# A change to a kernel

A Trainium2 kernel in raw Bass. Each change is traced through the code before it is run; then its result is given, and at the end why.

## The inputs

From the reference program:

~~~python
D_MODEL = 1024
BATCH = 1
SEQ = 512
DEPTH = 2
CONF_WIDTH = 512
CONF_KERNEL = 31
SC_WIDTH = 512
SC_KERNEL = 3
MLA_HEADS = 8
QK_NOPE = 64
QK_ROPE = 32
V_HEAD = 64
Q_LORA = 384
KV_LORA = 256
MLA_WIDTH = MLA_HEADS * V_HEAD
ROPE_THETA = 10000.0
Q_BLOCK = 128
N_BRANCH = 3
LN_EPS = 1e-5
RMS_EPS = 1e-6
DEEPNORM_ALPHA = (2 * DEPTH) ** 0.25
DEEPNORM_BETA = (8 * DEPTH) ** -0.25
ADA_SCALE = 0.5
IN_SIZES = (2 * CONF_WIDTH, CONF_WIDTH, 3 * SC_WIDTH, SC_WIDTH, Q_LORA, KV_LORA, QK_ROPE, MLA_WIDTH, N_BRANCH * D_MODEL)
D_IN = 2 * CONF_WIDTH + CONF_WIDTH + 3 * SC_WIDTH + SC_WIDTH + Q_LORA + KV_LORA + QK_ROPE + MLA_WIDTH + N_BRANCH * D_MODEL
CTX_LEN = 256
GRID_W = 64
N_MIXERS = 2
EXPAND = 2
D_INNER = EXPAND * D_MODEL
MLSTM_HEADS = 4
MLSTM_HEAD_DIM = D_INNER // MLSTM_HEADS
CHUNK = 64
CONV_K = 3
FOURIER_GROUPS = 8
FOURIER_GROUP_DIM = D_INNER // FOURIER_GROUPS
N_MLSTM_LAYERS = (DEPTH + 1) // 2
N_FOURIER_LAYERS = DEPTH // 2
EPS = 1e-6
H = MLSTM_HEADS
def setup_inputs(seed=0):
    out = dict(first_inputs(seed))
    for name, value in second_inputs(seed + 1).items():
        if name != "x":
            out[name + "_2"] = value
    return out
def setup_inputs(seed=0):
    import zlib
    import numpy as np
    out = dict(_drawn_inputs(seed))
    spreads = {}
    factors = {'b_ada': 8.0,
     'conv_a_w': 2.808,
     'conv_a_b': 8.0,
     'ln_a_g': 8.0,
     'ln_a_b': 8.0,
     'q_norm_g': 8.0,
     'kv_norm_g': 8.0,
     'w_uq': 8.0,
     'w_ukv': 4.372,
     'w_c_out': 4.558,
     'm_conv_b_2': 3.446,
     'm_b_i_2': 8.0}
    for name, (base, spread) in spreads.items():
        noise = np.random.default_rng([zlib.crc32(name.encode()), seed]).standard_normal(out[name].shape)
        drawn = base * np.exp(spread * noise) if base else spread * noise
        out[name] = __import__('jax').numpy.asarray(drawn.astype(out[name].dtype))
    for name, factor in factors.items():
        out[name] = (out[name] * factor).astype(out[name].dtype)
    return out
~~~

## The kernel

This version passes the check below. Parts that the changes do not touch are left out, as marked.

~~~python
from contextlib import ExitStack
import numpy as np
import concourse.bass as bass
from concourse import mybir
F32 = mybir.dt.float32
F32R = mybir.dt.float32r
I32 = mybir.dt.int32
ACT = mybir.ActivationFunctionType
ALU = mybir.AluOpType
AX = mybir.AxisListType.X
D = 1024
KT = D // 128
S = 512
L1 = 2
# ... lines 15 to 22 left out
SM_SCALE = (NOPE + ROPE) ** -0.5
# ... lines 24 to 37 left out
RING = 3
# ... lines 39 to 42 left out
PER_LAYER = 87
# ... lines 44 to 80 left out
def program(nc, io, known):
    ctx = ExitStack()
    with ctx:
        base = (nc.sbuf_base + 63) // 64 * 64
        names = [0]
        def at(offset, shape, dtype=F32):
# ... lines 87 to 91 left out
        R_H, R_U, R_W = 0, 16 * KB, 48 * KB
        R_ADA, R_L, R_B = 84 * KB, 92 * KB, 122 * KB
        R_T, R_Q, R_V, R_C = 138 * KB, 148 * KB, 180 * KB, 196 * KB
        T = 2 * KB
        x = at(R_H, [128, KT, S])
        uH, uL = at(R_U, [128, KT, S], F32R), at(R_U + 16 * KB, [128, KT, S], F32R)
# ... lines 98 to 114 left out
        q_lat, kv_lat = at(R_L, [128, 3, S]), at(R_L + 3 * T, [128, 2, S])
# ... lines 116 to 122 left out
        x_old = at(R_B, [128, KT, S])
        tmp = [at(R_T + T * i, [128, S]) for i in range(5)]
        b_pad = at(R_L + 9 * T, [128, TAPS_B - 1 + S])
        qf, kf = at(R_Q, [128, HEADS, S]), at(R_Q + 16 * KB, [128, HEADS, S])
        mH, mL = at(R_Q, [128, KT, S], F32R), at(R_Q + 16 * KB, [128, KT, S], F32R)
        sq_t = (tmp[0], tmp[1], tmp[4])
# ... lines 129 to 134 stand in the diff
        rope = at(R_C, [128, S])
        ident, mask, ones = (at(R_C + T + 512 * i, [128, 128]) for i in range(3))
        vec = at(R_C + 2 * T, [128, NVEC])
# ... lines 138 to 147 left out
        rs, eps_x, spare = at(o_small + 224, [128, 4]), at(o_small + 256, [128, 1]), at(o_small + 288, [128, 1])
# ... lines 149 to 156 left out
        banks = [ctx.enter_context(nc.psum_tensor(f"bank{i}", [128, 512], F32)) for i in range(8)]
        x_park = nc.dram_tensor("x_park", [KT, 128, S], F32, kind="Internal").ap()
        pe_done, act_done, dve_done = sem("pe_done"), sem("act_done"), sem("dve_done")
        weights_hi, weights_lo = sem("weights_hi"), sem("weights_lo")
        raw_landed = [sem(f"raw_landed{i}") for i in range(RING)]
        ada_landed = [sem(f"ada_landed{i}") for i in range(ADA_RING)]
        shift_landed, scale_landed = ([[sem(f"{n}_landed{g}{half}") for half in range(2)] for g in range(4)] for n in ("shift", "scale"))
# ... lines 164 to 240 left out
        for h in range(MH):
# ... lines 242 to 246 left out
            elif more:
# ... lines 248 to 263 left out
        def X_BANK(h, c): return (PAIR_A, PAIR_B, PAIR_C, PAIR_A)[c] if h == 0 else PAIR_B if (h, c) == (1, 1) else PAIR_C
        V_BANK = (6, 7, 2, 3, 6, 7)
        W_BANK = (0, 1, 6, 7)
# ... lines 267 to 272 stand in the diff
        P, A, Dn = cp.when, ca.when, cd.when
        def V(name, l=0, j=0, n=1):
            return vec[:, VEC[name, l] + j:VEC[name, l] + j + n]
        block = ctx.enter_context(nc.Block())
        def B_QL(l): return PER_LAYER * l
        def B_KVL(l): return PER_LAYER * l + 3
# ... lines 279 to 286 left out
        def B_O(l): return PER_LAYER * l + 79
# ... lines 288 to 309 left out
        def _(sp):
            def first_block(b):
                sp.dma_start(raw_of(b)[:], io["blocks"][b]).then_inc(own_landed if b in own_raw else raw_landed[b % RING], 16)
            def first_shift(g, half):
                tiles = io["w_ada"][8 * (g // 2) + 4 * half:8 * (g // 2) + 4 * half + 4].rearrange("t p c -> p t c")
                sp.dma_start(ada_first[g][SHIFT][half][:], tiles[:, :, W_ADA * (g % 2):W_ADA * (g % 2 + 1)]).then_inc(shift_landed[g][half], 16)
            def first_x(j):
                sp.dma_start(x[:, j, :], io["x"][j]).then_inc(x_landed[j], 16)
            def first_scale(g, half):
                tiles = io["w_ada"][16 + 8 * (g // 2) + 4 * half:16 + 8 * (g // 2) + 4 * half + 4].rearrange("t p c -> p t c")
                sp.dma_start(ada_first[g][SCALE][half][:], tiles[:, :, W_ADA * (g % 2):W_ADA * (g % 2 + 1)]).then_inc(scale_landed[g][half], 16)
# ... lines 321 to 377 left out
        def _(pool):
# ... lines 379 to 392 left out
            def key_rope_low(b):
                pool.wait_ge(weights_hi, b + 1)
                high, raw = (w[:].rearrange("p (t c) -> p t c", c=128) for w in (hi_of(b), raw_of(b)))
                for t in (0, KT // 2):
                    tiles = slice(t, t + KT // 2)
# ... lines 398 to 440 left out
        def _(act):
            split = [0]
            def split_to(n):
                while split[0] < min(n, NBLOCKS):
                    b = split[0]
                    if b in own_raw:
                        act.wait_ge(own_landed, 16)
                    elif b % RING == 0 and b:
                        act.wait_ge(raw_landed[0], 16 * (b // RING))
                    else:
                        act.wait_ge(raw_landed[b % RING], 16 * (b // RING + 1))
                    if b - RING in GATE_BLOCKS:
                        act.wait_ge(dve_done, Dn("gate_w", GATE_BLOCKS[b - RING]))
                    elif b >= 2 * RING:
                        act.wait_ge(pe_done, P("block", b - (2 * RING if b < 3 * RING else RING)))
                    if b in UKV_BLOCKS:
                        act.activation(w_hi[b % RING][:].rearrange("p (t h c) -> p t h c", t=2, h=HEADS),
                                       by_head(w_raw[b % RING]).rearrange("p h t c -> p t h c"), ACT.Copy).then_inc(weights_hi, 1)
                    else:
                        act.activation(hi_of(b)[:], raw_of(b)[:], ACT.Copy).then_inc(weights_hi, 1)
                    split[0] += 1
            def first_scale(half):
                tiles = io["w_ada"][16 + 4 * half:16 + 4 * half + 4].rearrange("t p c -> p t c")
                act.dma_start(ada_first[0][SCALE][half][:], tiles[:, :, 0:W_ADA]).then_inc(scale_landed[0][half], 16)
# ... lines 465 to 475 left out
            act.activation(c_t[:], c_in[:], ACT.Tanh, scale=0.5).then_inc(act_done, a("c_tanh"))
# ... lines 477 to 482 left out
            def root_ahead():
                act.activation(spare[:], eps_rms[:], ACT.Sqrt).then_inc(act_done, a())
            def layer_out(l, j):
                act.wait_ge(dve_done, Dn(l, "x_norm", j))
                act.activation(x[:, j, :], x[:, j, :], ACT.Identity, bias=V("ln_b", l, j)).then_inc(act_done, a(l, "y", j))
            def u_high(l, j):
# ... lines 489 to 491 left out
                act.activation(uH[:, j, :], tmp[U_TMP[j % 3]][:], ACT.Identity, bias=scale1[:, 1, j:j + 1]).then_inc(act_done, a(l, "uH", j))
            def norm_squares(tiles, js, cols, label, tmp=tmp, ready=None):
                for j in js:
# ... lines 495 to 499 left out
                    act.activation(tmp[j % n][:, 0:cols], tiles[:, j, :], ACT.Square).then_inc(act_done, a(*label, "sq", j))
            def summed_square(label, ring, j, ready):
# ... lines 502 to 505 left out
                act.activation(ring[j % n][:], x[:, j, :], ACT.Square).then_inc(act_done, a(*label, "sq", j))
            def norm_std(cols, n, label, tmp=tmp, bank=3):
# ... lines 508 to 510 left out
                act.activation(tmp[2][:, 0:cols], banks[bank][:, 0:cols], ACT.Sqrt, bias=eps_rms[:], scale=1.0 / (128 * n))\
                    .then_inc(act_done, a(*label, "std"))
            def norm_high(hi, j, cols, shift, label, tmp=tmp):
                act.wait_ge(dve_done, Dn(*label, "scaled", j))
                act.activation(hi[:, j, :], tmp[3 + j % 2][:, 0:cols], ACT.Identity, bias=shift).then_inc(act_done, a(*label, "uH", j))
            def x_source(l, i): return io["x"][i] if l == 0 else x_park[i]
# ... lines 517 to 525 stand in the diff
                    act.activation(dst, bank, func, **kw).then_inc(act_done, a(*label))
                    if step is not None:
                        split_to(step + 1 + RING)
                def square(dst, src, label, j, free):
                    if free is not None:
                        act.wait_ge(pe_done, P(*free))
# ... lines 532 to 549 stand in the diff
                    root_ahead()
                    split_to(2 * RING + 1)
# ... lines 552 to 558 stand in the diff
                for j in range(3):
# ... lines 560 to 565 stand in the diff
                act.activation(tmp[4][64:128, :], banks[7][0:64, :], ACT.Copy).then_inc(act_done, a(l, "k_rope_low"))
# ... lines 567 to 572 stand in the diff
                        for j in range(2):
                            act.wait_ge(dve_done, Dn(l, "kn", j))
                            act.activation(knH[:, j, :], kv_lat[:, j, :], ACT.Copy).then_inc(act_done, a(l, "knH", j))
                for h in range(HEADS):
# ... lines 577 to 579 left out
                    if h == 3:
                        split_to(B_UQ(l) + RING + 3)
                for t in range(4):
                    evac(v_tok[:, t, :], banks[KV_BANK[t % 2]][:], (l, "v", t), None)
                split_to(B_UKV(l) + 2 + RING)
                unit, scored = [0], [0]
                def exp_unit():
# ... lines 587 to 595 left out
                    act.activation(prob[:, u % 2, 0:n], banks[3 + u % 2][:, 0:n], ACT.Exp, bias=nb[:, u % 2:u % 2 + 1],
                                   scale=SM_SCALE, accum_out=rs[:, u % 4:u % 4 + 1]).then_inc(act_done, a(l, "exp", u))
                def scale_unit(u):
                    n = (UNITS[u][0] + 1) * 128
                    act.wait_ge(dve_done, Dn(l, "rsum", u))
                    act.activation(prob[:, u % 2, 0:n], prob[:, u % 2, 0:n], ACT.Copy, scale=ri[:, u % 2:u % 2 + 1]).then_inc(act_done, a(l, "scaled", u))
# ... lines 602 to 632 left out
                for j in range(NA):
                    def mid(j=j):
# ... lines 635 to 637 left out
                        act.activation(tmp[j % 2][:], banks[0][:], ACT.Tanh, scale=0.5).then_inc(act_done, a(l, "a2", j))
# ... lines 639 to 645 left out
                for j in range(NA):
                    for k, name in enumerate(("xb", "gc", "gb", "bg")):
                        def mid(j=j, k=k, name=name):
# ... lines 649 to 653 left out
                            if name == "bg":
# ... lines 655 to 658 left out
                                act.activation(tmp[0][:], banks[k % 2][:], ACT.Tanh, scale=0.5).then_inc(act_done, a(l, "bg", j))
# ... lines 660 to 663 left out
                for j in range(NA):
                    def mid(j=j):
# ... lines 666 to 670 left out
                        act.activation(tmp[0][:], banks[j % 2][:], ACT.Tanh, scale=0.5).then_inc(act_done, a(l, "ag", j))
                        split_to(B_AG(l) + j + 1 + RING)
                    units(24 + j, mid)
                for j in range(NA):
                    def mid(j=j):
                        act.wait_ge(pe_done, P(l, "cg", j))
                        act.wait_ge(dve_done, Dn(l, "csilu", j - 1) if j else Dn(l, "ag", NA - 1))
                        act.activation(tmp[0][:], banks[j % 2][:], ACT.Tanh, scale=0.5).then_inc(act_done, a(l, "cg", j))
# ... lines 679 to 683 left out
                def c_high(j):
# ... lines 685 to 687 left out
                    act.activation(cH[:, j, :], c_silu[:, j, :], ACT.Copy, scale=0.5).then_inc(act_done, a(l, "cH", j))
                def merge_gate(j, k):
# ... lines 690 to 693 left out
                    else:
                        act.wait_ge(dve_done, Dn(l, "mL", j - 2))
# ... lines 696 to 699 left out
                for j in range(NA):
                    act.wait_ge(dve_done, Dn(l, "a_cent", j))
                    act.activation(a_sq_t[j], a_acc[:, j, :], ACT.Square).then_inc(act_done, a(l, "a_sq", j))
                o_pair(15)
                act.wait_ge(pe_done, P(l, "a_sq", NA - 1))
                act.activation(tmp[2][:, 0:128], banks[3][:, 0:128], ACT.Sqrt, bias=eps_ln[:], scale=1.0 / WA).then_inc(act_done, a(l, "a_std"))
# ... lines 706 to 709 left out
                for j in range(NA):
# ... lines 711 to 716 left out
                    act.activation(tmp[j % 2][:], a_acc[:, j, :], ACT.Tanh, scale=0.5).then_inc(act_done, a(l, "a_tanh", j))
                merge_gate(0, 2)
                for j in range(NA):
                    act.wait_ge(dve_done, Dn(l, "a_out", j))
                    act.activation(aH[:, j, :], a_acc[:, j, :], ACT.Copy, scale=0.25).then_inc(act_done, a(l, "aH", j))
# ... lines 722 to 727 left out
                for q in range(4):
                    for n in range(6 if q else 0):
                        merge_gate(2 * q + n // 3, n % 3)
                        if l == L1 - 1 and q == 1:
# ... lines 732 to 734 left out
                    for n in range(6):
                        act.wait_ge(pe_done, P(l, "yb", 2 * q + n // 3, n % 3))
                        split_to(B_Y(l) + 9 * q + 6 + (n + 1) // 2 + RING)
                        if n >= 4:
                            c = n - 4
# ... lines 740 to 746 stand in the diff
                        act.wait_ge(pe_done, P(l, "yb", KT - 1, 2))
                        for i in range(KT // 2, KT):
                            act.dma_start(x_old[:, i, :], x_source(l, i)).then_inc(x_back, 16)
                    if l < L1 - 1:
                        continue
# ... lines 752 to 758 left out
                        norm_std(CTX, KT, ("nc",), ctx_tmp, 4)
                    if j in (5, 6):
# ... lines 761 to 767 stand in the diff
                        act.wait_ge(pe_done, P(l, "x_sq", j - 3))
                    act.activation(sq_t[j % 3][:], x[:, j, :], ACT.Square).then_inc(act_done, a(l, "x_sq", j))
                if l == L1 - 1:
                    for i in CONTEXT_PART[7]:
                        norm_high(cH2, i, CTX, ada[:, 3, i:i + 1], ("nc",), ctx_tmp)
                act.wait_ge(pe_done, P(l, "x_sq", KT - 1))
                act.activation(tmp[2][:, 0:128], banks[3][:, 0:128], ACT.Sqrt, bias=eps_x[:], scale=1.0 / D).then_inc(act_done, a(l, "x_std"))
            for j in range(KT):
                act.wait_ge(dve_done, Dn(L1 - 1, "x_norm", j))
                if j >= 3:
                    act.wait_ge(pe_done, P("n0", "sq", j - 3))
                act.activation(sq_t[j % 3][:], x[:, j, :], ACT.Square, bias=V("ln_b", L1 - 1, j)).then_inc(act_done, a("n0", "sq", j))
            norm_std(S, KT, ("n0",), bank=5)
            split_to(AB["gates", 0] + 1 + RING)
            for j in range(KT // 2):
                layer_out(L1 - 1, j)
            for j in range(KT):
                norm_high(uH, j, S, ada[:, 2, j:j + 1], ("n0",))
                if j + KT // 2 < KT:
                    layer_out(L1 - 1, j + KT // 2)
# ... lines 788 to 870 left out
            for h in range(MH):
# ... lines 872 to 906 left out
                for e in range(NC):
                    act.wait_ge(pe_done, P("k", h, e))
                    latents, context = KEY_BANK[e % 2]
                    act.activation(kH[:, e, CTX:], banks[latents][:], ACT.Copy, scale=DH ** -0.5).then_inc(act_done, a("kH", h, e))
                    act.activation(kH[:, e, 0:CTX], banks[context][:, 0:CTX], ACT.Copy, scale=DH ** -0.5).then_inc(act_done, a("kcH", h, e))
# ... lines 912 to 939 left out
                for i in range(4):
                    score_out(h, i)
                    if i == 0:
# ... lines 943 to 945 left out
                        act.activation(g_e[0:8, :], g_e[0:8, :], ACT.Ln, bias=ones[0:8, 0:1]).then_inc(act_done, a("g_ln"))
# ... lines 947 to 949 left out
            act.activation(m_cols[:, :, 2:4, :], m_cols[:, :, 2:4, :], ACT.Exp, scale=-1.0).then_inc(act_done, a("guard"))
# ... lines 951 to 955 left out
            for h in range(MH):
# ... lines 957 to 962 left out
                def weights_dir(i):
# ... lines 964 to 966 left out
                    for k in range(2):
                        bias = m_cols[:, i, k, 4 * k + h:4 * k + h + 1]
                        act.activation(w_dir[:, k, d0:d1], w_dir[:, k, d0:d1], ACT.Exp, bias=bias).then_inc(act_done, a())
# ... lines 970 to 1060 left out
            def fz_evac(g):
# ... lines 1062 to 1064 left out
                act.activation(f_b[:], banks[5][:, 0:HP], ACT.Copy, scale=V("not_first")).then_inc(act_done, a("f_b", g))
                if g + 1 == FG:
                    half_out()
                for c in range(2):
# ... lines 1069 to 1073 left out
                    act.activation(f_s[c][:], banks[c][:], ACT.Tanh, scale=0.5).then_inc(act_done, a("fz", g, c))
                    split_to(B_FZ(g) + c + 1 + RING)
            def fy_high(g):
                for c in range(2):
# ... lines 1078 to 1081 left out
                    act.activation(fyH[:, 2 * g + c, :], f_s[c][:], ACT.Copy, scale=0.5).then_inc(act_done, a("fyH", g, c))
            def half_out():
                act.wait_ge(dve_done, Dn("half_y"))
                act.activation(half_yH[:], half_t[:], ACT.Copy, scale=0.5).then_inc(act_done, a("half_yH"))
# ... lines 1086 to 1110 left out
        def _(dve):
            def wd(*label):
                dve.wait_ge(dve_done, Dn(*label) if label else cd.n)
            def wa(*label):
                dve.wait_ge(act_done, A(*label))
            def wp(*label):
                dve.wait_ge(pe_done, P(*label))
# ... lines 1118 to 1121 left out
            def low_of(scale, dst, src, hi, *label):
                dve.scalar_tensor_tensor(dst, src, scale, hi.bitcast(F32), ALU.mult, ALU.subtract).then_inc(dve_done, d(*label))
            dve.memset(ones[:], 1.0).then_inc(dve_done, d())
            dve.memset(eps_ln[:], LN_EPS).then_inc(dve_done, d())
            dve.memset(eps_x[:], LN_EPS / ALPHA ** 2).then_inc(dve_done, d())
# ... lines 1127 to 1138 left out
            def ada_folded(row, bias, first, n, slot):
                for m in range(4):
                    part, at = slice(32 * m, 32 * (m + 1)), 16 * slot
                    dve.tensor_tensor(ada[part, row, first:first + n], banks[7][part, at + m:at + 4 * n:4],
                                      V("b_ada", bias, first, n)[part, :], ALU.add).then_inc(dve_done, d())
# ... lines 1144 to 1197 left out
            def first_out(g):
# ... lines 1199 to 1201 left out
                shift, scale = (banks[7][:, at:at + 64:32] for at in (128, 192))
                dve.tensor_tensor(ada[:, 0, 2 * g:2 * g + 2], shift, V("b_ada", 0, 2 * g, 2), ALU.add).then_inc(dve_done, d())
                dve.tensor_tensor(scale1[:, 0, 2 * g:2 * g + 2], scale, scale1[:, 1, 2 * g:2 * g + 2], ALU.add).then_inc(dve_done, d("first_out", g))
# ... lines 1205 to 1229 left out
            def norm_recip(cols, label, tmp=tmp):
                wa(*label, "std")
                if cols == S:
                    dve.reciprocal(tmp[2][:, 0:S // 4], tmp[2][:, 0:S // 4]).then_inc(dve_done, d(*label, "rstd"))
                    wp(*label, "spread")
                    return
                dve.reciprocal(tmp[2][:, 0:cols], tmp[2][:, 0:cols]).then_inc(dve_done, d())
                wd()
            def norm_parts(tiles, hi, lo, js, cols, shift, label, tmp=tmp, ready=None, rstd=None):
                def low_part(j):
                    wa(*label, "uH", j)
                    dve.scalar_tensor_tensor(lo[:, j, :], tmp[3 + j % 2][:, 0:cols], shift(j), hi[:, j, :].bitcast(F32),
                                             ALU.add, ALU.subtract).then_inc(dve_done, d(*label, "uL", j))
                for j in js:
                    if j >= 2:
                        wd(*label, "uL", j - 2)
                    if ready:
                        wa(*ready(j))
                    dve.scalar_tensor_tensor(tmp[3 + j % 2][:, 0:cols], tiles[:, j, :], scale1[:, 1, j:j + 1],
                                             rstd[:] if rstd else tmp[2][:, 0:cols], ALU.mult, ALU.mult).then_inc(dve_done, d(*label, "scaled", j))
                    if j > js[0]:
                        low_part(j - 1)
# ... lines 1252 to 1257 stand in the diff
                gate = ada[:, l, 2 * KT:3 * KT]
                wd()
                dve.tensor_scalar(gate, gate, 1.0 / ALPHA, None, ALU.mult).then_inc(dve_done, d())
# ... lines 1261 to 1279 left out
            def spread_gates(h):
                b = AB["gates", h]
                dve.wait_ge(weights_lo, b + 1)
                if h >= 2:
                    wp("gate_k", h - 2, NC - 1)
# ... lines 1285 to 1292 left out
            for l in range(L1):
                if l == 0:
# ... lines 1295 to 1299 left out
                    fold_table()
                    scaled_vectors()
                    wa("rope_sin")
# ... lines 1303 to 1308 stand in the diff
                            .then_inc(dve_done, d(l, "u", j))
                    if j:
# ... lines 1311 to 1316 stand in the diff
                products(B_QL(l) + 3)
                wa(l, "q_std")
                dve.reciprocal(tmp[2][:, 0:128], tmp[2][:, 0:128]).then_inc(dve_done, d(l, "q", "rstd"))
                wp(l, "q", "spread")
                for j in range(3):
                    dve.scalar_tensor_tensor(q_lat[:, j, :], q_lat[:, j, :], V("q_norm_g", l, j), banks[2][:],
                                             ALU.mult, ALU.mult).then_inc(dve_done, d(l, "qn", j))
                for j in range(3):
                    wa(l, "qnH", j)
                    low(qnL[:, j, :], q_lat[:, j, :], qnH[:, j, :], l, "qnL", j)
# ... lines 1327 to 1340 left out
                dve.reciprocal(tmp[0][:], tmp[0][:]).then_inc(dve_done, d())
# ... lines 1342 to 1380 left out
                def row_recip(u):
# ... lines 1382 to 1384 left out
                    dve.reciprocal(ri[:, u % 2:u % 2 + 1], rs[:, u % 4:u % 4 + 1]).then_inc(dve_done, d(l, "rsum", u))
# ... lines 1386 to 1473 left out
                dve.reciprocal(tmp[2][:, 0:128], tmp[2][:, 0:128]).then_inc(dve_done, d(l, "a", "rstd"))
# ... lines 1475 to 1488 left out
                for j in range(KT):
# ... lines 1490 to 1498 left out
                    for jj in (j - 1, j):
                        c = 3 * (jj % 2)
                        for k in range(3):
# ... lines 1502 to 1504 left out
                            wp(l, "yb", jj, k)
# ... lines 1506 to 1516 left out
                if l + 1 < L1:
                    gate_over_alpha(0)
# ... lines 1519 to 1532 stand in the diff
                        norm_scales(3, 0)
                        norm_recip(CTX, ("nc",), ctx_tmp)
                    if l == L1 - 1 and j == 1:
# ... lines 1536 to 1541 stand in the diff
                        .then_inc(dve_done, d(l, "x_cent", j))
                if l == L1 - 1:
                    context_parts(CONTEXT_PART[7])
                wa(l, "x_std")
                dve.reciprocal(tmp[2][:, 0:128], tmp[2][:, 0:128]).then_inc(dve_done, d(l, "x", "rstd"))
                if l == L1 - 1:
                    frames()
                wp(l, "x", "spread")
            for j in range(KT):
                x_norm(L1 - 1, j)
# ... lines 1552 to 1554 left out
            norm_parts(x, uH, uL, range(KT), S, lambda j: ada[:, 2, j:j + 1], ("n0",), ready=lambda j: (L1 - 1, "y", j), rstd=banks[5])
            def conv(h, c, first=0, last=12):
                w = lambda k: V("m_conv_w", 0, 9 * (NC * h + c) + k)
                bias = V("m_conv_b", 0, NC * h + c)
# ... lines 1559 to 1572 left out
                for out, src, k in order[first:last]:
                    if out is line and k == 3 or out is grid and k == 0:
                        dve.tensor_scalar(out, src, w(k), bias, ALU.mult, ALU.add).then_inc(dve_done, d())
# ... lines 1576 to 1688 left out
            def weigh(h, i):
# ... lines 1690 to 1705 left out
                dve.reciprocal(den[:, 0:2], den[:, 0:2]).then_inc(dve_done, d())
# ... lines 1707 to 1877 left out
        def _(pe):
# ... lines 1879 to 1885 left out
            def chunk(out, tiles, label, ends=(), middle=None):
                for n, (b, s, xh, xl) in enumerate(tiles):
                    if n == len(tiles) // 2 and middle:
                        middle()
                    if n == 0 or b != tiles[n - 1][0]:
                        pe.wait_ge(weights_lo, b + 1)
                    wh, wl = w_at(b, s)
                    mm = product(out, wh, wl, xh, xl, n == 0, n == len(tiles) - 1)
                    if b in ends and n + 1 < len(tiles) and tiles[n + 1][0] != b:
                        mm.then_inc(pe_done, p("block", b))
                mm.then_inc(pe_done, p(*label))
                if tiles[-1][0] in ends:
                    cp.also("block", tiles[-1][0])
                for b in ends:
                    if b in [PER_LAYER * l + ADA_FOLD for l in range(L1)]:
                        fold_quarters(b // PER_LAYER)
            def u_chunk(bank, b, label, middle=None):
                chunk(bank[:], [(b, k, uH[:, k, :], uL[:, k, :]) for k in range(KT)], label, (b,), middle)
# ... lines 1904 to 1914 left out
            def first_chunks(out, b, labels, ready, xh=uH, xl=uL):
                for k in range(KT):
                    pe.wait_ge(dve_done, ready(k))
                    for n, bank in enumerate(out):
                        if k == 0:
                            pe.wait_ge(weights_lo, b + n + 1)
                        wh, wl = w_at(b + n, k)
                        mm = product(bank[:], wh, wl, xh[:, k, :], xl[:, k, :], k == 0, k == KT - 1)
                        if k == KT - 1:
                            mm.then_inc(pe_done, p(*labels[n]))
                            cp.also("block", b + n)
            def first_four(banks, labels):
                def step(k, n):
                    pe.wait_ge(dve_done, Dn(0, "uL", k))
# ... lines 1929 to 1959 left out
            def sum_rows(bank, tile, n, j, label):
                pe.matmul(bank[:], ones[:], tile, start=(j == 0), stop=(j == n - 1)).then_inc(pe_done, p(*label))
            def sum_quarters(bank, tile, first, last, label):
                for j in range(4):
                    mm = pe.matmul(bank[32 * j:32 * j + 32, 0:128], ones[:, 0:32], tile[:, 128 * j:128 * (j + 1)], start=first, stop=last)
                mm.then_inc(pe_done, p(*label))
            def spread(bank, quarters, label):
                pe.wait_ge(dve_done, Dn(*label, "rstd"))
# ... lines 1968 to 1971 left out
                mm.then_inc(pe_done, p(*label, "spread"))
# ... lines 1973 to 1975 left out
            def context_tile(c, middle=None):
                b = AB["x", 0, c]
                pe.wait_ge(dve_done, Dn("nc", "uL", KT - 1))
# ... lines 1979 to 2018 left out
            for l in range(L1):
                if l:
                    keep_busy(5, 1)
                    spread(banks[6], tmp[2], (l - 1, "x"))
# ... lines 2023 to 2030 stand in the diff
                    u_chunk(banks[6], B_KVL(l) + 1, (l, "kv_lat", 1))
                for j in range(3):
# ... lines 2033 to 2038 stand in the diff
                for j in range(2):
                    pe.wait_ge(act_done, A(l, "kv_lat_sq", j))
                    if j == 0:
                        pe.wait_ge(dve_done, Dn(l, "qn", 2))
                    sum_rows(banks[2], tmp[j % 2][:], 2, j, (l, "kv_sq", j))
# ... lines 2044 to 2049 left out
                for h in range(1, HEADS):
# ... lines 2051 to 2053 left out
                    tiles = [(B_UQ(l) + (3 * h + k) // 8, (3 * h + k) % 8, qnH[:, k, :], qnL[:, k, :]) for k in range(3)]
                    ends = [B_UQ(l) + i for i in range(3) if 3 * h <= 8 * i + 7 < 3 * h + 3]
                    chunk(banks[Q_BANK[h % 4]][:], tiles, (l, "q", h), ends)
# ... lines 2057 to 2172 left out
                for j in range(NA):
# ... lines 2174 to 2176 left out
                    sum_quarters(banks[3], a_sq_t[j], j == 0, j == NA - 1, (l, "a_sq", j))
                merge(0, 1, lambda: spread(banks[3], tmp[2], (l, "a")))
                for q in range(4):
# ... lines 2180 to 2183 left out
                    for c in range(2):
                        jj = 2 * q + c
                        for k in range(3):
# ... lines 2187 to 2193 left out
                            if n >= 5:
                                pe.wait_ge(dve_done, Dn(l, "gy", *divmod(n - 5, 3)))
                            b, half = B_Y(l) + 9 * q + 6 + (3 * c + k) // 2, (3 * c + k) % 2
# ... lines 2197 to 2209 stand in the diff
                sum_rows(banks[6], x[:, KT - 1, :], 2, 1, (l, "x_mean"))
                for j in range(KT):
                    pe.wait_ge(act_done, A(l, "x_sq", j))
                    sum_quarters(banks[3], sq_t[j % 3], j == 0, j == KT - 1, (l, "x_sq", j))
            def pair(b, slots, lat, con, bank_pair, label, free, end, middle=None):
# ... lines 2215 to 2218 left out
                for n, s in enumerate(slots):
                    if n == len(slots) // 2 and middle:
                        middle()
# ... lines 2222 to 2237 left out
            def start_gates():
                pe.wait_ge(dve_done, Dn("gate_zero"))
                pe.wait_ge(dve_done, Dn(L1 - 1, "x_norm", KT - 1))
# ... lines 2241 to 2288 left out
            for k in range(KT):
                pe.wait_ge(dve_done, Dn("n0", "uL", k))
# ... lines 2291 to 2605 left out
def second_blocks(g):
# ... lines 2607 to 2625 left out
    wo = tiles_of(g["m_w_out_2"][0])
# ... lines 2627 to 2678 left out
def kernel(**inputs):
# ... lines 2680 to 2682 left out
    def build(known):
        nc = bacc.Bacc("TRN2", target_bir_lowering=False, num_devices=1)
        io = {n: nc.dram_tensor(n, a.shape, mybir.dt.from_np(a.dtype), kind="ExternalInput").ap() for n, a in arrays.items()}
        io["out"] = nc.dram_tensor("out", (KT, 128, S), F32, kind="ExternalOutput").ap()
# ... lines 2687 to 2691 left out
~~~

## The check

Each version is built for the chip and then run in the instruction-level simulator with its race detector on. The run must end, and the outputs must be finite and agree with the reference within bounds. A version can fail by a data race, a semaphore race, a deadlock, NaN or inf, wrong values, a read of memory that it has not written, or a refusal by the build. The simulator fills memory that was never written with NaN and refuses most reads of bytes that still belong to an earlier tile.

## Change 1, to the kernel above

~~~diff
--- before.py
+++ after.py
@@ -129,6 +129,7 @@
         v_tok = at(R_V, [128, 4, HEADS * VH])
         prob, prob_t = at(R_V + 8 * KB, [128, 2, S]), at(R_V + 12 * KB, [128, 2, S])
         cH, cL = at(R_V, [128, NA, S], F32R), at(R_V + 8 * KB, [128, NA, S], F32R)
+        x_sq_t = (tmp[0][:], tmp[1][:], tmp[4][:], tmp[2][:], prob[:, 0, :], prob[:, 1, :])
         a_sq_t = (tmp[0][:], tmp[1][:], tmp[2][:], prob[:, 0, :])
         c_silu = at(R_L + 9 * T, [128, NA, S])
         a_gate, o_t = at(R_H, [128, NA, S]), at(R_H + 8 * KB, [128, NA, S])
@@ -267,6 +268,8 @@
         GQ, GK = 0, NC
         GATE_BLOCKS = {AB["gates", h]: h for h in range(MH)}
         OUT_BANK = (7, 2)
+        OFFSET = {4: (0, 1, 5), 5: (2, 3, 6), 6: (7,)}
+        SQUARES = (4, 0, 1, 5, 2, 3, 6, 7)
         CONTEXT_PART = {5: range(4), 6: range(4, 6), 7: range(6, KT)}
         cp, ca, cd = (Count(known and known[i]) for i in range(3))
         p, a, d = cp.mark, ca.mark, cd.mark
@@ -517,9 +520,9 @@
             for l in range(L1):
                 for j in range(KT if l else 0):
                     u_high(l, j)
-                def park_layer(l):
+                def park_layer(l, js):
                     act.wait_ge(act_done, A(l, "y", KT - 1))
-                    for j in range(KT):
+                    for j in js:
                         act.dma_start(x_park[j], x[:, j, :]).then_inc(x_parked, 16)
                 def evac(dst, bank, label, step, func=ACT.Copy, **kw):
                     act.wait_ge(pe_done, P(*label))
@@ -532,18 +535,14 @@
                     act.wait_ge(act_done, A(l, label, j))
                     act.activation(dst, src, ACT.Square).then_inc(act_done, a(l, label + "_sq", j))
                 for j in range(3):
-                    made_ahead = l and j == 1
-                    evac(q_lat[:, j, :], banks[(0, 1, 4)[j]][:], (l, "q_lat", j), B_QL(l) + j if l and j != 1 else None)
-                    if made_ahead:
-                        for i in range(KT):
-                            layer_out(l - 1, i)
-                        split_to(B_QL(l) + j + 1 + RING)
+                    evac(q_lat[:, j, :], banks[(0, 1, 4)[j]][:], (l, "q_lat", j), None)
                 if l == 0:
                     evac(kv_lat[:, 0, :], banks[3][:], (l, "kv_lat", 0), None)
                 for j in range(3):
                     square(tmp[U_TMP[j]][:], q_lat[:, j, :], "q_lat", j, None)
                 if l:
-                    evac(kv_lat[:, 0, :], banks[3][:], (l, "kv_lat", 0), B_KVL(l))
+                    split_to(B_QL(l) + 2 + RING)
+                    evac(kv_lat[:, 0, :], banks[3][:], (l, "kv_lat", 0), None)
                 else:
                     act.wait_ge(dve_done, Dn("rope_angle"))
                     act.activation(rope[64:128, :], tmp[4][64:128, :], ACT.Sin).then_inc(act_done, a("rope_sin"))
@@ -552,7 +551,9 @@
                 act.wait_ge(pe_done, P(l, "q_sq", 2))
                 act.activation(tmp[2][:, 0:128], banks[2][:, 0:128], ACT.Sqrt, bias=eps_rms[:], scale=1.0 / QL).then_inc(act_done, a(l, "q_std"))
                 if l:
-                    park_layer(l - 1)
+                    split_to(B_KVL(l) + 1 + RING)
+                    for i in range(KT):
+                        layer_out(l - 1, i)
                 evac(kv_lat[:, 1, :], banks[6][:], (l, "kv_lat", 1), None)
                 for j in range(2):
                     square(tmp[j % 2][:], kv_lat[:, j, :], "kv_lat", j, None)
@@ -560,6 +561,8 @@
                     act.wait_ge(dve_done, Dn(l, "qn", j))
                     act.activation(qnH[:, j, :], q_lat[:, j, :], ACT.Copy).then_inc(act_done, a(l, "qnH", j))
                 split_to(B_KVL(l) + 2 + RING)
+                if l:
+                    park_layer(l - 1, range(3))
                 act.wait_ge(pe_done, P(l, "kv_sq", 1))
                 act.activation(tmp[0][:], banks[2][:], ACT.Sqrt, bias=eps_rms[:], scale=1.0 / KVL).then_inc(act_done, a(l, "kv_std"))
                 act.wait_ge(pe_done, P(l, "k_rope"))
@@ -567,6 +570,8 @@
                 split_to(B_KR(l) + 1 + RING)
                 for h in range(HEADS):
                     evac(qf[0:NOPE, h, :], banks[Q_BANK[h % 4]][0:NOPE, :], (l, "q", h), None)
+                    if l and h < KT - 3:
+                        park_layer(l - 1, (3 + h,))
                     if h in (2, 4):
                         split_to(B_UQ(l) + RING + h // 2)
                     if h == 3:
@@ -740,7 +745,20 @@
                             j = 2 * q + c
                             act.wait_ge(dve_done, Dn(l, "m", j))
                             act.activation(mH[:, j, :], sig[3 * c][:], ACT.Copy, scale=0.5).then_inc(act_done, a(l, "mH", j))
+                def x_squares(ns):
+                    for n in ns:
+                        j = SQUARES[n]
+                        act.wait_ge(dve_done, Dn(l, "r" if j >= KT // 2 else "x_off", j))
+                        if n >= 6:
+                            act.wait_ge(pe_done, P(l, "x_sq", n - 6))
+                        act.activation(x_sq_t[n % 6], x[:, j, :], ACT.Square).then_inc(act_done, a(l, "x_sq", n))
                 for j in range(KT):
+                    if l < L1 - 1 and j in (5, 6):
+                        x_squares(range(3 * j - 15, 3 * j - 12))
+                    if l < L1 - 1 and j == KT - 1:
+                        root_ahead()
+                        x_squares((6, 7))
+                        continue
                     act.wait_ge(pe_done, P(l, "wo", j))
                     split_to(B_O(l) + j + 1 + RING)
                     if j == 0:
@@ -761,7 +779,11 @@
                         for i in CONTEXT_PART[j]:
                             norm_high(cH2, i, CTX, ada[:, 3, i:i + 1], ("nc",), ctx_tmp)
                 if l < L1 - 1:
-                    root_ahead()
+                    act.wait_ge(dve_done, Dn(l, "x_var"))
+                    act.activation(tmp[2][:, 0:128], tmp[2][:, 0:128], ACT.Sqrt, bias=eps_x[:], scale=1.0 / D).then_inc(act_done, a(l, "x_std"))
+                    act.wait_ge(pe_done, P(l, "wo", KT - 1))
+                    split_to(B_O(l) + KT + RING)
+                    continue
                 for j in range(KT):
                     act.wait_ge(dve_done, Dn(l, "x_cent", j))
                     if j >= 3:
@@ -1252,6 +1274,8 @@
                 low_part(js[-1])
             def x_norm(l, j):
                 dve.scalar_tensor_tensor(x[:, j, :], x[:, j, :], V("ln_g", l, j), banks[6][:], ALU.mult, ALU.mult).then_inc(dve_done, d(l, "x_norm", j))
+            def x_cent(l, j):
+                dve.scalar_tensor_tensor(x[:, j, :], banks[7][:], -1.0 / D, x[:, j, :], ALU.mult, ALU.add).then_inc(dve_done, d(l, "x_cent", j))
             def context_parts(js):
                 norm_parts(ctx_x, cH2, cL2, js, CTX, lambda i: ada[:, 3, i:i + 1], ("nc",), ctx_tmp)
             def gate_over_alpha(l):
@@ -1303,6 +1327,7 @@
                     dve.tensor_scalar(rope[64:128, :], rope[64:128, :], r_sign, None, ALU.mult).then_inc(dve_done, d("rope"))
                 for j in range(KT + 1 if l else 0):
                     if j < KT:
+                        wd(l - 1, "x_cent", j)
                         if j >= 3:
                             wd(l, "uL", j - 3)
                         dve.scalar_tensor_tensor(tmp[U_TMP[j % 3]][:], x[:, j, :], scale1[:, 0, j:j + 1], banks[6][:], ALU.mult, ALU.mult)\
@@ -1311,6 +1336,8 @@
                         wa(l, "uH", j - 1)
                         dve.scalar_tensor_tensor(uL[:, j - 1, :], tmp[U_TMP[(j - 1) % 3]][:], scale1[:, 1, j - 1:j], uH[:, j - 1, :].bitcast(F32),
                                                  ALU.add, ALU.subtract).then_inc(dve_done, d(l, "uL", j - 1))
+                    if 0 < j < KT - 1:
+                        x_cent(l - 1, j + 1)
                 for j in range(KT if l else 0):
                     x_norm(l - 1, j)
                 products(B_QL(l) + 1)
@@ -1519,14 +1546,28 @@
                     gate_over_alpha(l + 1)
                     input_scales(l + 1)
                 dve.wait_ge(x_front_back, 16 * (KT // 2) * (l + 1))
+                def offset(tiles, j):
+                    wd()
+                    dve.scalar_tensor_tensor(tiles[:, j, :], banks[6][:], -2.0 / D, tiles[:, j, :], ALU.mult, ALU.add).then_inc(dve_done, d(l, "x_off", j))
                 for j in range(KT):
                     if j == KT // 2:
                         dve.wait_ge(x_back, 16 * (KT // 2) * (l + 1))
+                        if l < L1 - 1:
+                            wp(l, "x_pivot")
+                            offset(x_old, j)
                     wp(l, "wo", j)
                     held = x if j < KT // 2 else x_old
+                    if l < L1 - 1 and j >= KT // 2:
+                        wd(l, "x_off", j)
                     dve.scalar_tensor_tensor(x[:, j, :], banks[j % 2][:], ada[:, l, 2 * KT + j:2 * KT + j + 1], held[:, j, :], ALU.mult, ALU.add)\
                         .then_inc(dve_done, d(l, "r", j))
-                    if 0 < j < KT - 1:
+                    if l < L1 - 1:
+                        if j % 4 and j < KT - 1:
+                            wd()
+                            dve.tensor_tensor(tmp[3][:], x[:, j - 1, :] if j % 4 == 1 else tmp[3][:], x[:, j, :], ALU.add).then_inc(dve_done, d(l, "r_sum", j))
+                        for i in OFFSET.get(j, ()):
+                            offset(x if i < KT // 2 else x_old, i)
+                    elif 0 < j < KT - 1:
                         wd()
                         dve.tensor_tensor(tmp[3][:], x[:, 0, :] if j == 1 else tmp[3][:], x[:, j, :], ALU.add).then_inc(dve_done, d(l, "r_sum", j))
                     if l == L1 - 1 and j == 4:
@@ -1536,6 +1577,21 @@
                         clear_gates()
                     if l == L1 - 1 and j in (5, 6):
                         context_parts(CONTEXT_PART[j])
+                if l < L1 - 1:
+                    wp(l, "x_off_sum")
+                    dve.tensor_scalar(tmp[2][:, 0:128], banks[4][:, 0:128], -1.0 / D, None, ALU.mult).then_inc(dve_done, d())
+                    wd()
+                    dve.tensor_tensor(tmp[2][:, 0:128], tmp[2][:, 0:128], banks[4][:, 0:128], ALU.mult).then_inc(dve_done, d())
+                    wp(l, "x_sq", KT - 1)
+                    wd()
+                    dve.tensor_tensor(tmp[2][:, 0:128], tmp[2][:, 0:128], banks[3][:, 0:128], ALU.add).then_inc(dve_done, d(l, "x_var"))
+                    wa(l, "x_std")
+                    dve.reciprocal(tmp[2][:, 0:128], tmp[2][:, 0:128]).then_inc(dve_done, d(l, "x", "rstd"))
+                    wp(l, "x_mean")
+                    x_cent(l, 0)
+                    x_cent(l, 1)
+                    wp(l, "x", "spread")
+                    continue
                 wp(l, "x_mean")
                 for j in range(KT):
                     dve.scalar_tensor_tensor(x[:, j, :], banks[6][:], -1.0 / D, x[:, j, :], ALU.mult, ALU.add)\
@@ -2023,8 +2079,7 @@
                     keep_busy(5, 2)
                 turn = lambda: spread(banks[2], tmp[2], (l, "q"))
                 if l:
-                    first_chunks(banks[0:2], B_QL(l), [(l, "q_lat", j) for j in range(2)], lambda k: Dn(l, "uL", k))
-                    u_chunk(banks[4], B_QL(l) + 2, (l, "q_lat", 2))
+                    first_chunks((banks[0], banks[1], banks[4]), B_QL(l), [(l, "q_lat", j) for j in range(3)], lambda k: Dn(l, "uL", k))
                     u_chunk(banks[3], B_KVL(l), (l, "kv_lat", 0))
                 else:
                     first_four([banks[0], banks[1], banks[4], banks[3]], [*((l, "q_lat", j) for j in range(3)), (l, "kv_lat", 0)])
@@ -2033,6 +2088,7 @@
                     pe.wait_ge(act_done, A(l, "q_lat_sq", j))
                     sum_quarters(banks[2], tmp[U_TMP[j]], j == 0, j == 2, (l, "q_sq", j))
                 if l:
+                    pe.wait_ge(dve_done, Dn(l - 1, "x_norm", KT - 1))
                     u_chunk(banks[6], B_KVL(l) + 1, (l, "kv_lat", 1), turn)
                 key_rope_chunk(l, None if l else turn)
                 pe.wait_ge(act_done, A(l, "q_std"))
@@ -2197,13 +2253,33 @@
                             xh, xl = ((aH, aL), (bH, bL), (cH, cL))[k]
                             chunk(banks[2 + n % 5][:], [(b, 4 * half + i, xh[:, i, :], xl[:, i, :]) for i in range(NA)],
                                   (l, "yb", jj, k), (b,) if half else ())
+                def pivot_sum(l):
+                    pe.wait_ge(dve_done, Dn(l, "r_sum", KT // 2 - 1))
+                    sum_rows(banks[6], tmp[3][:], 1, 0, (l, "x_pivot"))
+                def x_square_sums(ns):
+                    for n in ns:
+                        pe.wait_ge(act_done, A(l, "x_sq", n))
+                        sum_quarters(banks[3], x_sq_t[n % 6], n == 0, n == KT - 1, (l, "x_sq", n))
                 pe.wait_ge(act_done, A(l, "mg", KT - 1, 2))
                 first_chunks(banks[0:2], B_O(l), [(l, "wo", j) for j in range(2)], lambda k: Dn(l, "mL", k), mH, mL)
                 for j in range(2, KT):
                     pe.wait_ge(dve_done, Dn(l, "r", j - 2))
-                    chunk(banks[j % 2][:], [(B_O(l) + j, k, mH[:, k, :], mL[:, k, :]) for k in range(KT)], (l, "wo", j), (B_O(l) + j,))
+                    middle = None
+                    if l < L1 - 1:
+                        middle = {4: lambda: pivot_sum(l), KT - 1: lambda: x_square_sums(range(6))}.get(j)
+                    chunk(banks[j % 2][:], [(B_O(l) + j, k, mH[:, k, :], mL[:, k, :]) for k in range(KT)], (l, "wo", j), (B_O(l) + j,), middle)
                     if l == L1 - 1 and 2 <= j <= 4:
                         norm_sums(range(3 * j - 6, min(3 * j - 3, KT)), CTX, ("nc",), ctx_tmp, 4)
+                if l < L1 - 1:
+                    pe.wait_ge(dve_done, Dn(l, "r_sum", KT - 2))
+                    sum_quarters(banks[4], tmp[3], True, False, (l, "x_off_first"))
+                    x_square_sums((6,))
+                    pe.wait_ge(dve_done, Dn(l, "r", KT - 1))
+                    sum_quarters(banks[4], x[:, KT - 1, :], False, True, (l, "x_off_sum"))
+                    x_square_sums((KT - 1,))
+                    sum_rows(banks[7], tmp[3][:], 2, 0, (l, "x_mean_first"))
+                    sum_rows(banks[7], x[:, KT - 1, :], 2, 1, (l, "x_mean"))
+                    continue
                 pe.wait_ge(dve_done, Dn(l, "r_sum", KT - 2))
                 sum_rows(banks[6], tmp[3][:], 2, 0, (l, "x_mean_first"))
                 pe.wait_ge(dve_done, Dn(l, "r", KT - 1))
~~~

### Trace

1. The hunks, in diff order.
- `x_sq_t`: six square buffers, `tmp[0]`, `tmp[1]`, `tmp[4]`, `tmp[2]`, `prob[:,0]`, `prob[:,1]`.
- `OFFSET`, `SQUARES`: order tables.
- ACT layer start: `park_layer(l, js)`; the q_lat evacuations lose their splits; `layer_out` moves after `q_std`; parking is split 3 + one per head.
- ACT wo loop: `x_squares` at j=5, 6, 7; then `x_std` comes from `x_var`.
- DVE: `x_cent` helper, interleaved with `u`; offsets by a pivot in bank 6; variance from banks 4 and 3; mean in bank 7.
- PE: three-bank `first_chunks` (0, 1, 4); new wait on `x_norm` 7; `pivot_sum`; square sums in bank 3; x_off sums in bank 4; mean in bank 7.

2. Algebra. For l=0, `j % 4 and j < KT - 1` runs at j=1,2,3,5,6. j=1 makes tmp3 = x0+x1, and j=3 makes x0..x3. The ones-matmul gives their total over 512 features, and `-2.0 / D` = -1/512 subtracts that half's mean. After the offset the first half sums to zero. j=5 restarts tmp3 as x4+x5, j=6 adds x6, and PE adds x7 separately. Bank 4 and bank 7 therefore hold the total of the whole offset vector. Variance: -s²/D + sum of squares, then Sqrt with scale 1/D and `eps_x`. `x_cent` subtracts s/D. This equals the former centring, up to rounding.

3. Is each tile offset exactly once, and before it is squared? 4 is offset in `x_old` at the top of j=4. `OFFSET[4]` handles x0, x1, x_old5; `OFFSET[5]` handles x2, x3, x_old6; `OFFSET[6]` handles x_old7. `wd(l, "x_off", j)` stands before `r` for j=4..7. Squares of 0..3 wait on `x_off`, squares of 4..7 on `r`. All eight are covered, each once.

4. Does tmp3 get overwritten under the pivot matmul? The write at j=5 follows `wp(l, "x_pivot")` at j=4. tmp3's last reader, `x_mean_first` in bank 7, finishes before `wp(l, "x_mean")`, which precedes any `u` write.

5. Deadlock in the wo loop.
- PE wo4 middle needs `r_sum` 3, which needs wo3: issued earlier.
- DVE j=4 needs the pivot and x_back. ACT issues those loads after the yb wait, ahead of its j=5 work.
- ACT j=5 squares 4, 0, 1 need DVE's j=4 work, hence wo4. Splits at j=3 and j=4 reached B_O+7 and B_O+8 as exclusive bounds, so blocks B_O+6 and B_O+7 already have high parts.
- PE wo7 waits `r` 5, and in its middle squares 0..5. ACT makes 3..5 at j=6 from `r` 5, `x_off` 2 and 3, none of which needs wo7.
- ACT square 6 waits `r` 6 and PE `x_sq` 0 (inside wo7); square 7 waits `r` 7 and `x_sq` 1. PE's tail waits in the same order. No cycle.

6. Labels. The ACT `continue` at j=7 drops `wo` 7's wait and split. After `x_std` stand `P(l, "wo", KT - 1)` and `split_to(B_O(l) + KT + RING)`: 79+8+3 = 90 = next B_QL+3. High parts exist through block B_QL+2.

7. Square buffers. `prob` lies at R_V+8K..12K, under `cL`. The last `cL` reader is a yb chunk, before wo on PE; square 4 waits `r` 5, after wo5. Slots 0 and 1 are reused at n=6, 7 after PE `x_sq` 0, 1. tmp2 is square slot 3; DVE rewrites tmp2 after `wp(l, "x_off_sum")`, and PE has finished squares 0..6 by then, as matmuls complete in order. An older reader of tmp0 through a possible `sig` alias would be finished, since wo needs all `mL`.

8. PSUM. Banks 2..6 carried yb; their readers precede `mL` 7, so banks 3, 4, 6 are free. The sums during a wo chunk use other banks, and `sum_quarters` starts one group per quadrant, as the Trainium skill's PSUM page requires for `first_mm` clearing. Bank 4: the start flag comes with tmp3 and the second sum has none; matmuls between go to bank 3. Bank 7: could a layer-1 ada fold still be unread? `gate_over_alpha(l + 1)` and `input_scales(l + 1)` stand before the DVE wo loop, and PE reaches bank 7 only after `r` 7. The fold's own lines are left out.

9. Operands. Each new DVE op has at most a single PSUM input: `banks[6]` with x or `x_old` in `offset`; `banks[7]` with x; `banks[4]` alone; tmp2 with `banks[4]`; tmp2 with `banks[3]`; the tmp3 adds have none. The Trainium skill's limit of one PSUM tensor input per VectorE instruction is kept. Same-engine reads after writes have `wd()` between them, and ACT's in-place Sqrt waits `x_var`.

10. `x_cent` and `u`. Tiles 0, 1 are centred before the layer; trips j=1..6 centre 2..7. `wd(l - 1, "x_cent", j)` guards each `u`: trip 2 waits the op issued on trip 1, and trip 7 the one on trip 6. `x_norm` follows it all. Before x0 is overwritten, its square is read, by `wp(l, "x_sq", KT - 1)`.

11. Does layer 1 overwrite bank 6 or 7 under DVE? `spread` rewrites bank 6 after rstd, later than all offsets. kv_lat 1 goes to bank 6 only after `Dn(l - 1, "x_norm", KT - 1)`; the key rope chunk, whose bank 7 ACT evacuates, follows on PE. That one wait also covers all bank 7 `x_cent` reads. Bank 4 is written from uL 0 on, after `x_var`; bank 3 later still.

12. Does holding three weight blocks stall? `first_chunks` needs weights_lo up to B_QL+3. The high parts exist by step 6 and fit three slots. The low ring's size and the body of `products` are left out. `products(B_QL+1)` and `(+3)` follow the u loop, which waits on no PE work of these chunks. The skipped `ends` fold for block +2 loses nothing: layer 0 passes its block 2 through `first_four`, so the fold block is elsewhere.

13. ACT order in layer 1: three evacuations, squares, `split_to(B_QL+5)` waiting blocks +0 and +1, then kv_lat 0, whose block +3 is now split. After `q_std`, `split_to(B_QL+7)` waits +2 and +3, both done. `layer_out` needs `x_norm`; PE's kv_lat 1 needs the same. DVE reaches `x_norm` through uH alone, so nothing circles.

14. Parking: 3 + heads 0..4 = 8 DMAs, tiles 0..7 once, all after `y` 7. The total on `x_parked` stays 128. Its waiters are left out; later writers of R_H (`a_gate`, `o_t`) depend on them.

15. Weighing. No fault follows from the printed lines. The riskiest new access is the delayed reading of banks 6 and 7 in the next layer, closed by PE's wait on `x_norm` 7; the unseen low ring and `x_parked` waiters keep some doubt. The version is forecast to pass.

Verdict before the run: it passes the check (chance of passing: 80 in 100).

### Result

The version passed the check. It also gave the right result on a Trainium2 chip.

## Why change 1 passed

A near version failed with a data race:

~~~text
PsumBankConflict: PSUM bank conflict (core 0): PE WRITE(bank6) and the earlier DVE READ(bank6) both use PSUM bank 6, partitions 0-31, and nothing orders them: the earlier instruction is DVE instruction #648 and engine PE is only synchronized with DVE instructions through #640.
[cut]
~~~

From that version to this one:

~~~diff
--- before.py
+++ after.py
@@ -2089,4 +2089,5 @@
                     sum_quarters(banks[2], tmp[U_TMP[j]], j == 0, j == 2, (l, "q_sq", j))
                 if l:
+                    pe.wait_ge(dve_done, Dn(l - 1, "x_norm", KT - 1))
                     u_chunk(banks[6], B_KVL(l) + 1, (l, "kv_lat", 1), turn)
                 key_rope_chunk(l, None if l else turn)
~~~

The fragile place is bank 6 at the start of layer 1. `spread` leaves the per-column factor there, and every `x_norm` reads `banks[6]`. PE then writes the same bank with `(l, "kv_lat", 1)`.

Before the change, ACT ran `layer_out(l - 1, i)` for all tiles inside the q_lat evacuations, ahead of the q_lat squares. `layer_out` waits on `x_norm`, so PE's `pe.wait_ge(act_done, A(l, "q_lat_sq", j))` also implied that `x_norm` had finished. The change moves `layer_out` behind `q_std`, and that indirect order is gone.

The new `pe.wait_ge(dve_done, Dn(l - 1, "x_norm", KT - 1))` restores it directly. It also covers the `x_cent` reads of bank 7, which come earlier on DVE, before `key_rope_chunk`.

The near version lacks only this line. Its message names a PE write and an earlier DVE read of bank 6, DVE instruction #648, with PE synchronized through #640. In the code the last `uL` that `first_chunks` waits for is followed by exactly eight `x_norm` instructions. So #640 is likely `uL` 7 and #648 the last `x_norm`; the message prints no labels. The Trainium skill's PSUM page says that two engines on one bank and quadrant at once raise a hardware error; the near version on a chip is not run.

The trace in hindsight. The forecast was right. Step 11 decided it: it closes bank 6 and bank 7 with the wait on `x_norm` 7, the very line whose absence fails.
Step 7 has one false wait: "square 4 waits `r` 5". `SQUARES[4]` is 2, so it waits `x_off` 2. DVE issues that after `r` 5, so the order against `cL` still holds.
Step 11 did not name what had protected bank 6 before: the earlier place of `layer_out`.
The low-ring, `products`, `x_parked` waiters, bank 7 fold and possible `sig` alias doubts in steps 7, 8, 12 and 14 rested on left-out lines; the pass shows no fault there in the simulator.

To carry over. When a change moves waits on one engine to a later point, list which other engines relied on them indirectly. For each PSUM bank rewritten there, find a wait that still covers its last reader.
